# A change to a kernel

A Trainium2 kernel in raw Bass. Each change is traced through the code before it is run; then its result is given, and at the end why.

## The inputs

From the reference program:

~~~python
D_MODEL = 1024
BATCH = 1
SEQ = 512
DEPTH = 2
MEM_LEN = 256
D_MIX = D_MODEL
GLA_WIDTH = 3 * D_MIX // 8
GLA_HEADS = 4
GLA_DV = GLA_WIDTH // GLA_HEADS
GLA_DK = GLA_DV // 2
GLA_RANK = 16
GLA_TAU = 16.0
GLA_CHUNK = 64
DSA_WIDTH = 3 * D_MIX // 8
DSA_DH = 64
DSA_HEADS = DSA_WIDTH // DSA_DH
IDX_HEADS = 8
IDX_DIM = 64
TOPK_MAX = 256
Q_BLOCK = 128
CONV_CH = D_MIX - GLA_WIDTH - DSA_WIDTH
CONV_WIDTH = 31
NUM_BUCKETS = 32
MAX_DISTANCE = 128
X_HEADS = 4
X_DH = 64
N_GROUPS = 4
EXPERTS_PER_GROUP = 4
N_EXPERTS = N_GROUPS * EXPERTS_PER_GROUP
TOPK_EXPERTS = 2
D_EXPERT = 512
NORM_EPS = 1e-6
IN_SIZES = (GLA_HEADS * GLA_DK, GLA_HEADS * GLA_DK, GLA_WIDTH, GLA_RANK, GLA_WIDTH,
            DSA_WIDTH, DSA_WIDTH, DSA_WIDTH, IDX_HEADS * IDX_DIM, IDX_DIM, IDX_HEADS,
            2 * CONV_CH)
D_IN = sum(IN_SIZES)
kernel_name = "hybrid_gla_dsa_conformer_hmoe"
~~~

The reference program's inputs, by name, type and shape:

~~~text
x: float32 [1, 512, 1024]
mem: float32 [1, 256, 1024]
rel_bias: float32 [32, 6]
norm_mix: float32 [2, 1024]
w_in: float32 [2, 1024, 3416]
gla_wa2: float32 [2, 16, 192]
gla_ba: float32 [2, 192]
gla_onorm: float32 [2, 96]
dsa_qnorm: float32 [2, 64]
dsa_knorm: float32 [2, 64]
conv_w: float32 [2, 31, 256]
conv_b: float32 [2, 256]
conv_ln_g: float32 [2, 256]
conv_ln_b: float32 [2, 256]
w_out: float32 [2, 1024, 1024]
norm_x: float32 [2, 1024]
norm_mem: float32 [2, 1024]
w_cq: float32 [2, 1024, 256]
w_ckv: float32 [2, 1024, 512]
x_qnorm: float32 [2, 64]
x_knorm: float32 [2, 64]
w_co: float32 [2, 256, 1024]
norm_ffn: float32 [2, 1024]
w_rg: float32 [2, 1024, 4]
b_rg: float32 [2, 4]
w_re: float32 [2, 1024, 16]
b_re: float32 [2, 16]
w_gate: float32 [2, 16, 1024, 512]
w_up: float32 [2, 16, 1024, 512]
w_down: float32 [2, 16, 512, 1024]
~~~

## The kernel

This version passes the check below. Parts that the changes do not touch are left out, as marked.

~~~python
from contextlib import ExitStack
import concourse.bass as bass
from concourse import mybir
import numpy as np
F32 = mybir.dt.float32
I32 = mybir.dt.int32
U32 = mybir.dt.uint32
U8 = mybir.dt.uint8
F32R = mybir.dt.float32r
ALU = mybir.AluOpType
ACT = mybir.ActivationFunctionType
AX = mybir.AxisListType.X
P = 128
D, S, L, M = 1024, 512, 2, 256
KD = D // P
NT = S // P
# ... lines 17 to 34 left out
SIZES = dict(gq=GH * GK, gk=GH * GK, gv=GH * GV, lr=RANK, gr=GH * GV, dq=AH * AD, dk=AH * AD, dv=AH * AD,
# ... lines 36 to 40 left out
CHUNKS = [
    [(0, COL["ik"], ID), (ID, COL["lr"], RANK), (ID + RANK, COL["iw"], IH)],
    [(0, COL["iq"], IH * ID)],
    [(0, COL["dq"], AH * AD)],
    [(0, COL["dk"], AH * AD)],
# ... lines 46 to 52 left out
def host_constants():
    p, c = np.arange(P)[:, None], np.arange(P)[None, :]
    ident = (p == c).astype(np.float32)
    same_head = (p // 64 == c // 64).astype(np.float32)
    before = (p < c).astype(np.float32)
# ... lines 58 to 68 left out
    cf = np.concatenate([ident, same_head, before, iota, tok, steps, gated], 1)
# ... lines 70 to 98 left out
def program(nc, A, out):
    ctx = ExitStack()
    with ctx:
        def sb(name, shape, dt=F32):
            return ctx.enter_context(nc.sbuf_tensor(name, shape, dt))
# ... lines 104 to 136 left out
        ident, same_head = cf[:, 0:P], cf[:, P:2 * P]
        before, iota = cf[:, 2 * P:3 * P], cf[:, 3 * P:4 * P]
# ... lines 139 to 143 left out
        psw = ctx.enter_context(nc.psum_tensor("ps", [P, 8 * 512], F32))
        ps = [psw[:, 512 * i:512 * i + 512] for i in range(8)]
# ... lines 146 to 151 left out
        s_const, s_tables, s_line, s_toep, s_ones = (ctx.enter_context(nc.semaphore(n)) for n in (
# ... lines 153 to 162 left out
        sN = {n: sem(n) for n in (
            "proj_done", "proj_out", "dots_done", "heads_in", "rests_in",
            "relu_done", "relu_used", "causal_done", "conv_done", "sq_ready", "sum_done", "sums_root", "normed",
# ... lines 166 to 192 left out
        def engine(eng, own):
            def do(ins, mark=None, wait=True):
                s = sN[mark] if mark else own
                count[s] = count.get(s, 0) + 1
                ins.then_inc(s, 1)
                if wait:
                    eng.wait_ge(s, count[s])
            return do
        def root(do, out, src, n, mark, wait=True):
            do(nc.scalar.activation(out, src, ACT.Sqrt, bias=epst[0:out.shape[0], :], scale=1.0 / n), mark, wait=wait)
        def inverse_roots(act, do, banks, n, summed, mark, rows=P, outs=None):
            for m, bank in enumerate(banks):
                act.wait_ge(sN[summed], m + 1)
                do(nc.scalar.activation(ps[bank][0:rows, :], ps[bank][0:rows, :], ACT.Ln, bias=epst[0:rows, :], scale=1.0 / n))
            for m, bank in enumerate(banks):
                out = outs[m][0:rows, :] if outs else ps[bank][0:rows, :]
                do(nc.scalar.activation(out, ps[bank][0:rows, :], ACT.Exp, scale=-0.5), mark, wait=False)
        place = [-(-nc.sbuf_base // 32) * 32]
        def lay(name, shape, dt=F32):
            t = nc.alloc_sbuf_tensor_at(name, shape, dt, offset=place[0])
            place[0] += 4 * int(np.prod(shape[1:]))
            return t
        slots_at = place[0]
        arena = lay("arena", [P, 6 * SLOT])
        place_of_scratch = place[0]
        scratch = lay("scratch", [P, 7680])
        hT = lay("hT", [P, KD, S])
        place_of_mixg = place[0]
        mixg = lay("mixg", [P, GH, S])
        mixr = lay("mixr", [P, 5, S])
        place_of_sel = place[0]
# ... lines 224 to 229 stand in the diff
        wh = [lay(f"head_{n}", [P, c, w], F32R) for n, c, w in KINDS]
        wl = [lay(f"rest_{n}", [P, c, w], F32R) for n, c, w in KINDS]
        xg = lay("xg", [P, D])
        xh, xl = lay("xg_head", [P, KD, P], F32R), lay("xg_rest", [P, KD, P], F32R)
        he = lay("he", [P, F])
        hh, hl = lay("he_head", [P, F // P, P], F32R), lay("he_rest", [P, F // P, P], F32R)
        yb = lay("yb", [P, D])
        behind = place_of_sel + 4 * (3 * S + KD * LOADED[0])
        hot_rows = nc.alloc_sbuf_tensor_at("hot_rows", [P, NT, P], F32, offset=behind)
        hot = nc.alloc_sbuf_tensor_at("hot", [P, NT, P], F32, offset=behind + 4 * NT * P)
        up = 3 * SLOT
        SPLIT = [2, 3, 4, 5]
        iq_head = nc.alloc_sbuf_tensor_at("iq_head", [P, KD, 512], F32R, offset=place_of_scratch + 4 * 3072)
        hT_head = nc.alloc_sbuf_tensor_at("hT_head", [P, KD, S], F32R, offset=x_at)
        hT_rest = nc.alloc_sbuf_tensor_at("hT_rest", [P, KD, S], F32R, offset=slots_at + 4 * (up + 3072))
        w_head = [nc.alloc_sbuf_tensor_at(f"w_head{i}", [P, KD, 512], F32R, offset=at)
                  for i, at in enumerate((slots_at + 4 * (up + 7168), place_of_mixg))]
        w_rest = [nc.alloc_sbuf_tensor_at(f"w_rest{i}", [P, KD, 512], F32R, offset=slots_at + 4 * SLOT * i) for i in range(NSLOT)]
        ya = [[view(arena, at + D * t, D) for t in range(NT)] for at in (2 * SLOT, up + SLOT)]
        last_raw, last_head, last_rest = (w[:, :, :].rearrange("p (c a) n -> p c (a n)", a=2) for w in (raw[0], wh[0], wl[0]))
        w_first = nc.alloc_sbuf_tensor_at("w_first", [P, KD * LOADED[0]], F32, offset=place_of_sel + 4 * 3 * S)
        rsw = rs[:, :, :].rearrange("p n s -> p (n s)")
        line, onehot = view(rsw, 0, 384, rows=AH), view(rsw, 384, 384, rows=NB)
        def chunk_at(n):
            return view(arena, n % NSLOT * SLOT, KD, 512) if n else view(w_first, 0, KD, LOADED[0])
        def load_chunk(sp, l, n):
            w_in = A["w_in"][l:l + 1].rearrange("o (c p) n -> p (o c) n", p=P)
            for dst, col, width in CHUNKS[n]:
                sp.dma_start(chunk_at(n)[:, :, dst:dst + width], w_in[:, :, col:col + width]).then_inc(s_w[n % NSLOT], 16)
        def gather_rows(gp, k, t):
            gp.indirect_dma_start(out=ya[k][t], out_offset=None, in_=yrows,
# ... lines 261 to 285 left out
        def row_root(act, do, t):
            do(nc.scalar.activation(xg[:, :], x[:, t, :], ACT.Square, accum_out=small[:, t:t + 1]))
            root(do, small[:, 4 + t:5 + t], small[:, t:t + 1], D, "rows_root")
        def row_inverse(dve, do, t, mark=None):
            dve.wait_ge(sN["rows_root"], t + 1)
            do(nc.vector.reciprocal(small[:, 12 + t:13 + t], small[:, 4 + t:5 + t]), mark, wait=mark is None)
        def row_out(dve, do, l, t, q, mark):
            dve.wait_ge(sN["rows_tr"], 2 * t + q + 1)
            at = NPC * l + PC["gmix"] + 4 * q
            do(nc.vector.tensor_tensor(hT[:, 4 * q:4 * q + 4, P * t:P * t + P], ps[4 + q][:, :].rearrange("p (c t) -> p c t", t=P),
                                       vecs[:, at:at + 4].unsqueeze(2).to_broadcast([P, 4, P]), ALU.mult), mark, wait=False)
# ... lines 297 to 308 left out
        for l in range(L):
# ... lines 310 to 316 left out
            wide = [rs[:, 0, :], rs[:, 1, :], sq[:, 0, :], sq[:, 1, :]]
            ik2 = sq[:, 1, :]
# ... lines 319 to 334 left out
            dq, dk = view(scratch, 3072, 3, S), view(scratch, 4608, 3, S)
# ... lines 336 to 361 left out
            def OP_BANK(n):
                return (0, 1, 3)[n % 3]
            JOBS = [(0, 0, ID + RANK + IH, "T", "ik", 0)]
            JOBS += [(1, P * i, P, "T", "iq", i) for i in range(4)]
            JOBS += [(2, P * i, P, "T", "dq", i) for i in range(3)] + [(3, P * i, P, "T", "dk", i) for i in range(3)]
            JOBS += [(4, 0, AH * AD, "tok", "dv", i) for i in range(NT)]
            JOBS += [(5, P * i, P, "T", "gq", i) for i in range(2)] + [(5, 2 * P + P * i, P, "T", "gk", i) for i in range(2)]
            BEFORE_STEPS = len(JOBS)
            JOBS += [(6, P * i, P, "T", "ca", i) for i in range(2)] + [(6, CC + P * i, P, "T", "cg", i) for i in range(2)]
            JOBS += [(7, 0, GH * GV, "tok", "gv", i) for i in range(NT)]
            JOBS += [(None, 0, P, "kt", "kt", i) for i in range(2)]
            JOBS += [(8, 0, P, "T", "gr", 0)] + [(None, 0, P, "upd", "upd", c) for c in range(3)]
            JOBS += [(8, P, P, "T", "gr", 1)] + [(None, 0, GV, "o", "o", h) for h in range(2)]
            JOBS += [(8, 2 * P, P, "T", "gr", 2)] + [(None, 0, GV, "o", "o", h) for h in range(2, GH)]
            NJ = len(JOBS)
            def k_of(chunk):
                return chunk % NSLOT
            def chunks_loaded(chunk):
                return 16 * sum(len(CHUNKS[c]) for c in range(k_of(chunk), chunk + 1, NSLOT))
            def done(name):
                return max(n for n, j in enumerate(JOBS) if j[4] == name) + 1
            DEST = dict(iq=lambda i: iq[:, i, :],
                        ca=lambda i: cin[:, i, CW - 1:], cg=lambda i: csig[:, i, :], dq=lambda i: dq[:, i, :],
                        dk=lambda i: dk[:, i, :], dv=lambda i: dv[:, i, :], gq=lambda i: gq[:, i, :],
                        gk=lambda i: gk[:, i, :], gv=lambda i: gv[:, i, :], gr=lambda i: gr[:, i, :],
                        kt=lambda i: kdecT[:, :, i, :])
            AFTER_IDX = done("iq")
            STEPS = [(i, h) for i in range(NT) for h in range(AH)]
# ... lines 390 to 395 stand in the diff
            parts, pace = [], 0.0
            for n in range(BEFORE_STEPS, NJ):
                for c in range(KD if JOBS[n][0] is not None else 1):
                    parts.append((n, c))
            total = sum(LENGTH[JOBS[n][4]] for n, c in parts)
            work_of, left, spent = [], list(parts), 0.0
            for n in range(NS):
                pace += EARLY_US if n < EARLY else (total - EARLY * EARLY_US) / (LAST_FILLED - EARLY)
                mine = []
                while left and (spent < pace or n == NS - 1) and not (JOBS[left[0][0]][4] == "o" and n < FIRST_O):
                    mine.append(left.pop(0))
                    spent += LENGTH[JOBS[mine[-1][0]][4]]
                work_of.append(mine)
            def ended_in(n):
                return [j for j, c in work_of[n] if c == (KD if JOBS[j][0] is not None else 1) - 1]
            def step_of(job):
                return next(n for n in range(NS) if job in ended_in(n))
            PRODUCTS = [None] + [(v, e) for v in range(NLEV) for e in range(2)]
            NP = len(PRODUCTS)
            FACTORED = step_of(done("cg") - 1) + 1
            STATES = step_of(done("upd") - 1) + 1
            FIRST_TAP, LAST_TAP, MEAN = step_of(done("cg") - 1) + 1, 21, 22
            def taps_of(n):
                a, b = (max(0, min(2 * CW, 2 * CW * (m - FIRST_TAP) // (LAST_TAP + 1 - FIRST_TAP))) for m in (n, n + 1))
                return range(a, b)
            def head_rows(h):
                pieces = [(r, 32, (GV * h + r) // P, (GV * h + r) % P) for r in range(0, GV, 32)]
                return [(0, GV, 0, 0)] if h == 0 else [(0, 64, 1, 64), pieces[2]] if h == 2 else pieces
# ... lines 424 to 426 left out
            def _(sp):
# ... lines 428 to 437 left out
                for n in range(NSLOT, len(CHUNKS)):
                    sp.wait_ge(sN["proj_done"], max(m for m, j in enumerate(JOBS) if j[0] == n - NSLOT) + 1)
                    load_chunk(sp, l, n)
                    if n == NSLOT and l == 0:
                        sp.wait_ge(s_line, 2)
                        sp.dma_start(bline.rearrange("(h j) -> h j", j=384), line).then_inc(s_toep, 16)
                        sp.wait_ge(s_toep, 16)
                        sp.dma_start(skew[0:P * AH * 384].rearrange("(p i) -> p i", p=P),
                                     bass.AP(tensor=bline.tensor, offset=0, ap=[[0, P], [1, AH * 384]])).then_inc(s_toep, 16)
                        sp.wait_ge(s_toep, 32)
                        sp.dma_start(bfar[:, :], A["rel_bias"][NB - 1:NB, :].to_broadcast([P, AH]))\
                          .then_inc(s_toep, 16)
                        sp.dma_start(toep[:, :, :], bass.AP(tensor=skew.tensor, offset=P - 1,
                                                            ap=[[AH * 384 - 1, P], [384, AH], [1, 2 * P]])).then_inc(s_toep, 16)
# ... lines 452 to 462 left out
                sp.wait_ge(sN["proj_done"], done("o"))
                sp.dma_start(view(arena, 0, GC, D), w[:, 0:GC, :]).then_inc(sN["wo_in"], 16)
                sp.dma_start(wo[KD - 1], w[:, KD - 1, :]).then_inc(sN["wo_in"], 16)
                sp.wait_ge(sN["proj_done"], NJ)
                sp.dma_start(mem, A["mem"][0].rearrange("(n p) d -> p n d", p=P)).then_inc(sN["mem_in"], 16)
                sp.wait_ge(sN["pv_done"], NS)
                sp.dma_start(wckv, layer("w_ckv").rearrange("o (c p) n -> p (o c) n", p=P)).then_inc(sN["wckv_in"], 16)
                if l == 0:
                    sp.wait_ge(s_zero, 32)
            @block.tensor
            def _(pe):
                if l == 0:
                    pe.wait_ge(s_const, 16)
                    for t in range(NT):
                        row_turned(pe, t)
                        idle_products(2)
                pe.wait_ge(sN["rows_hT"], NT)
                pe.wait_ge(sN["rows_hA"], NT)
                def split_project(n):
                    chunk, col, width, kind, name, i = JOBS[n]
                    wl = w_rest[k_of(chunk)]
                    if chunk == 1:
                        wh = iq_head
                        pe.wait_ge(sN["heads_in"], 3 + i)
                        if i:
                            pe.wait_ge(sN["rests_in"], i)
                    else:
# ... lines 490 to 496 stand in the diff
                        if kind == "T":
                            o, at = ps[n % 2][0:width, :], slice(col, col + width)
                            pairs = ((wh[:, c, at], hT_head[:, c, :]), (wl[:, c, at], hT_head[:, c, :]), (wh[:, c, at], hT_rest[:, c, :]))
                        else:
                            o, at, tile = ps[n % 2][:, 0:width], slice(col, col + width), slice(P * i, P * i + P)
                            pairs = ((hT_head[:, c, tile], wh[:, c, at]), (hT_head[:, c, tile], wl[:, c, at]), (hT_rest[:, c, tile], wh[:, c, at]))
                        for a, (lhs, rhs) in enumerate(pairs):
                            last = nc.tensor.matmul(o, lhs, rhs, start=(c == 0 and a == 0), stop=(c == KD - 1 and a == 2))
                    last.then_inc(sN["proj_done"], 1)
                def project(n, chunks=range(KD)):
                    chunk, col, width, kind, name, i = JOBS[n]
                    k = chunk % NSLOT
                    first = JOBS.index(next(j for j in JOBS if j[0] == chunk))
                    if n == first and 0 in chunks:
                        pe.wait_ge(s_w[k], 16 * sum(len(CHUNKS[c]) for c in range(k, chunk + 1, NSLOT)))
                    if n >= 2 and 0 in chunks:
                        pe.wait_ge(sN["proj_out"], n - 1)
                    w = chunk_at(chunk)
                    if chunk == 1 or chunk in SPLIT:
                        split_project(n)
                        return
                    for c in chunks:
                        if kind == "T":
                            last = nc.tensor.matmul(ps[n % 2][0:width, :], w[:, c, col:col + width], hT[:, c, :],
                                                    start=(c == 0), stop=(c == KD - 1))
                        else:
                            last = nc.tensor.matmul(ps[n % 2][:, 0:width], hT[:, c, P * i:P * i + P],
# ... lines 524 to 571 left out
                            k = lev[v % 2][r, h // 2, P * c:P * c + P]
                            q = k.rearrange("p (n w) -> p n w", w=2 * HALVES[v])[:, :, HALVES[v]:]
                            last = nc.tensor.matmul(o, k, q, start=True, stop=True)
                    last.then_inc(sN["lev_mm"], 1)
                for n in range(done("ik") + 1):
                    project(n)
                if l == 0:
                    pe.wait_ge(s_tables, 64)
                    nc.tensor.matmul(ps[4][0:AH, 0:384], small[0:NB, 56:56 + AH], onehot, start=True, stop=True)\
                      .then_inc(s_line, 1)
                pe.wait_ge(sN["proj_out"], done("ik"))
                for i in range(2):
                    nc.tensor.matmul(ps[6 + i][:, :], wa2[:, i, :], lrT, start=True, stop=True).then_inc(sN["a_done"], 1)
                for i in range(NT):
                    last = nc.tensor.transpose(ps[5][:, (RANK + IH) * i:(RANK + IH) * (i + 1)], lrwT[:, P * i:P * i + P],
                                               ident[0:RANK + IH, 0:RANK + IH])
                last.then_inc(sN["iw_t"], 1)
                for n in range(done("ik") + 1, AFTER_IDX):
                    project(n)
                pe.wait_ge(sN["proj_out"], AFTER_IDX)
                pe.wait_ge(sN["sig_abs"], 2)
                pe.wait_ge(sN["iw_out"], 1)
                for n, (i, h) in enumerate(DOTS):
                    if n >= 4:
                        pe.wait_ge(sN["relu_done"], n - 3)
                    r = pair_rows(h, ID)
                    nc.tensor.matmul(ps[4 + n % 4][:, 0:P * (i + 1)], iq[r, h // 2, P * i:P * i + P],
# ... lines 599 to 605 stand in the diff
                for n in range(6):
                    project(AFTER_IDX + 1 + n)
                    head_sum(n)
                for n in range(AFTER_IDX + 7, BEFORE_STEPS):
                    project(n)
                pe.wait_ge(sN["normed"], 6)
                pe.wait_ge(sN["proj_out"], done("dv"))
                def logits(n):
                    i, h = STEPS[n]
                    r = pair_rows(h, AD)
                    if n >= 2:
                        pe.wait_ge(sN["lg_out"], n - 1)
                    nc.tensor.matmul(ps[4 + n % 2][:, 0:P * (i + 1)], dq[r, h // 2, P * i:P * i + P],
                                     dk[r, h // 2, 0:P * (i + 1)], start=True, stop=True).then_inc(sN["lg_done"], 1)
                def turn(n):
                    i, h = STEPS[n]
                    pe.wait_ge(sN["p_norm"], n + 1)
                    if n >= 2:
                        pe.wait_ge(sN["pt_out"], n - 1)
                    for j in range(i + 1):
                        last = nc.tensor.transpose(ps[6 + n % 2][:, P * j:P * j + P], lg[:, n % 2, P * j:P * j + P], ident)
                    last.then_inc(sN["pt_done"], 1)
                def values(n):
                    i, h = STEPS[n]
                    pe.wait_ge(sN["pt_out"], n + 1)
                    if h == 0 and i:
                        pe.wait_ge(sN["tile_out"], i)
# ... lines 633 to 687 left out
            def _(act):
                do = engine(act, ca_)
                if l == 0:
                    act.dma_start(cf[:, :], A["cf"]).then_inc(s_const, 16)
# ... lines 692 to 697 left out
                def evacuate(n):
                    chunk, col, width, kind, name, i = JOBS[n]
                    act.wait_ge(sN["proj_done"], n + 1)
                    if kind == "o":
                        for r, rows, c, at in head_rows(i):
                            last = nc.scalar.activation(mixg[at:at + rows, c, :], ps[n % 2][r:r + rows, :], ACT.Copy)
                        last.then_inc(sN["proj_out"], 1)
                        if i:
                            act.wait_ge(sN["proj_out"], n + 1)
                            do(nc.scalar.activation(wide[i - 1], mixg[:, i - 1, :], ACT.Square), "squares", wait=False)
                        return
                    if kind == "upd":
                        act.wait_ge(sN["at_zero"], 2)
                        src = ps[n % 2][:, 0:384].rearrange("p (i d) -> p i d", i=2)
                        for e in range(2):
                            at = (slice(64 * e, 64 * e + GK), slice(0, 2), slice(GV * e, GV * e + GV))
                            last = nc.scalar.activation(st[at[0], i, at[1], at[2]], src[at], ACT.Copy)
# ... lines 715 to 720 left out
                    nc.scalar.activation(DEST[name](i), src, ACT.Copy, scale=scale).then_inc(sN["proj_out"], 1)
# ... lines 722 to 724 left out
                def rows_head():
# ... lines 726 to 729 left out
                    for c in (slice(0, 4), slice(4, KD)):
                        nc.scalar.activation(hT_head[:, c, :], hT[:, c, :], ACT.Copy).then_inc(sN["heads_in"], 1)
                def iq_heads():
                    act.wait_ge(s_w[1], chunks_loaded(1))
                    for i in range(4):
                        at = slice(P * i, P * i + P)
                        nc.scalar.activation(iq_head[:, :, at], chunk_at(1)[:, :, at], ACT.Copy).then_inc(sN["heads_in"], 1)
                def chunk_head(m):
                    chunk, w = SPLIT[m], LOADED[SPLIT[m]]
                    act.wait_ge(s_w[k_of(chunk)], chunks_loaded(chunk))
                    if m == 1:
                        act.wait_ge(sN["dots_done"], len(DOTS))
                    if m >= 2:
                        act.wait_ge(sN["proj_done"], done(("dq", "dk")[m - 2]))
                    nc.scalar.activation(w_head[m % 2][:, :, 0:w], chunk_at(chunk)[:, :, 0:w], ACT.Copy).then_inc(sN["heads_in"], 1)
                rows_head()
                iq_heads()
                act.wait_ge(sN["proj_done"], 1)
                nc.scalar.activation(lrwT, ps[0][ID:ID + RANK + IH, :], ACT.Copy)
                for r in range(0, P, ID):
                    last = nc.scalar.activation(ik2[r:r + ID, :], ps[0][0:ID, :], ACT.Copy)
                last.then_inc(sN["proj_out"], 1)
                evacuate(done("ik"))
                chunk_head(0)
                for i in range(2):
                    act.wait_ge(sN["a_done"], i + 1)
                    act.wait_ge(sN["sig_abs"], i + 4)
                    do(nc.scalar.activation(ld[:, i, :], b[:, i, :], ACT.Abs))
                    do(nc.scalar.activation(ld[:, i, :], ld[:, i, :], ACT.Exp, scale=-1.0))
                    do(nc.scalar.activation(ld[:, i, :], ld[:, i, :], ACT.Ln, bias=ones[:, 0:1]), "sig_ln")
                for n in range(done("ik") + 1, AFTER_IDX):
                    evacuate(n)
                act.wait_ge(sN["b_ready"], 2)
                for n, (i, h) in enumerate(DOTS):
                    act.wait_ge(sN["dots_done"], n + 1)
                    if n >= 4:
                        act.wait_ge(sN["relu_used"], n - 3)
                    nc.scalar.activation(relu[:, n % 4, 0:P * (i + 1)], ps[4 + n % 4][:, 0:P * (i + 1)], ACT.Relu,
                                         scale=ID ** -0.5).then_inc(sN["relu_done"], 1)
                chunk_head(1)
                for n in range(6):
                    evacuate(AFTER_IDX + n)
# ... lines 772 to 778 stand in the diff
                evacuate(AFTER_IDX + 6)
                for n in range(6):
                    act.wait_ge(sN["sum_done"], n + 1)
                    e, by = (epsq, float(AD)) if n < 3 else (epst, 1.0)
                    do(nc.scalar.activation(ps[QK_SUMS[n]], ps[QK_SUMS[n]], ACT.Ln, bias=e[:, :], scale=by / AD))
                evacuate(AFTER_IDX + 7)
                for n in range(6):
                    do(nc.scalar.activation(ps[QK_SUMS[n]], ps[QK_SUMS[n]], ACT.Exp, scale=-0.5), "sums_root", wait=False)
                for n in range(AFTER_IDX + 8, BEFORE_STEPS):
                    evacuate(n)
                def exps(n):
                    i, h = STEPS[n]
                    act.wait_ge(sN["lg_out"], n + 1)
                    s = lg[:, n % 2, 0:P * (i + 1)]
                    nc.scalar.activation(s, s, ACT.Exp, bias=small[:, 8 + n % 2:9 + n % 2],
                                         accum_out=small[:, 10 + n % 2:11 + n % 2]).then_inc(sN["exp_done"], 1)
                def turned(n):
                    i, h = STEPS[n]
                    act.wait_ge(sN["pt_done"], n + 1)
                    if n >= 2:
                        act.wait_ge(sN["pv_done"], n - 1)
                    nc.scalar.activation(pT[:, n % 2, 0:P * (i + 1)], ps[6 + n % 2][:, 0:P * (i + 1)], ACT.Copy)\
                      .then_inc(sN["pt_out"], 1)
                def tile_output(i):
                    act.wait_ge(sN["pv_done"], AH * (i + 1))
                    nc.scalar.activation(mixr[:, 0:3, P * i:P * i + P], ps[3][:, 0:3 * P].rearrange("p (c t) -> p c t", t=P),
                                         ACT.Copy).then_inc(sN["tile_out"], 1)
                def level_decays(v):
# ... lines 807 to 810 left out
                    do(nc.scalar.activation(d[:, :, :half], d[:, :, :half], ACT.Exp, scale=-1.0), "lev_e", wait=False)
                exps(0)
                for n in range(NS):
# ... lines 814 to 818 left out
                    if n == FACTORED:
                        act.wait_ge(sN["el_done"], 1)
                        do(nc.scalar.activation(kdec, kdec, ACT.Exp, scale=-1.0), "decays", wait=False)
                        do(nc.scalar.activation(qexp, b, ACT.Exp), "decays", wait=False)
# ... lines 823 to 827 left out
                for i in range(2):
                    act.wait_ge(sN["cen_done"], i + 1)
                    do(nc.scalar.activation(csq[:, i, :], mixr[:, 3 + i, :], ACT.Square), "squares", wait=False)
                tile_output(NT - 1)
                for j in range(GC):
                    act.wait_ge(sN["osum"], j + 1)
                    do(nc.scalar.activation(ps[4 + j], ps[4 + j], ACT.Ln, bias=epst[:, :], scale=1.0 / GV), wait=False)
                act.wait_ge(sN["conv_sums"], 2)
                do(nc.scalar.activation(ps[2], ps[2], ACT.Ln, bias=epst[:, :], scale=1.0 / CC))
                for j in range(GC):
                    do(nc.scalar.activation(wide[j], ps[4 + j], ACT.Exp, scale=-0.5), "roots", wait=False)
                do(nc.scalar.activation(ps[2], ps[2], ACT.Exp, scale=-0.5), "roots", wait=False)
                act.wait_ge(sN["proj_out"], NJ)
                for j in range(GC):
                    do(nc.scalar.activation(gr[:, j, :], gr[:, j, :], ACT.Silu), "gr_ready", wait=False)
                for i in range(2):
                    act.wait_ge(sN["cnorm"], i + 1)
                    do(nc.scalar.activation(mixr[:, 3 + i, :], mixr[:, 3 + i, :], ACT.Silu, scale=pc("clg", i), bias=pc("clb", i)), "gr_ready",
                       wait=False)
            @block.vector
            def _(dve):
                do = engine(dve, cv_)
                if l == 0:
# ... lines 851 to 854 left out
                    dve.wait_ge(s_const, 16)
# ... lines 856 to 866 left out
                def rows_rests(c):
                    do(nc.vector.tensor_tensor(hT_rest[:, c, :], hT[:, c, :], hT_head[:, c, :].bitcast(F32), ALU.subtract), "sig_abs", wait=False)
# ... lines 869 to 871 left out
                do(nc.vector.tensor_tensor(w_rest[1][:, :, 0:P], chunk_at(1)[:, :, 0:P], iq_head[:, :, 0:P].bitcast(F32), ALU.subtract), "sig_abs",
                   wait=False)
# ... lines 874 to 884 left out
                for i in range(2):
                    dve.wait_ge(sN["sig_ln"], i + 1)
                    do(nc.vector.scalar_tensor_tensor(b[:, i, :], b[:, i, :], 0.0, ld[:, i, :], ALU.min, ALU.subtract))
# ... lines 888 to 909 left out
                for n in range(6):
                    t = (dq if n < 3 else dk)[:, n % 3, :]
                    dve.wait_ge(sN["sums_root"], n + 1)
                    do(nc.vector.scalar_tensor_tensor(t, t, pc("dqn" if n < 3 else "dkn"), ps[QK_SUMS[n]][:, :], ALU.mult, ALU.mult),
# ... lines 914 to 941 left out
                def differences(v):
# ... lines 943 to 946 left out
                    do(nc.vector.tensor_tensor(halves(lev[v % 2], half), bv, bv[:, :, half - 1:half].to_broadcast([P, 2 * S // (2 * half), 2 * half]),
                                               ALU.subtract), "lev_d")
# ... lines 949 to 968 left out
                def decay_to_end():
                    dve.wait_ge(sN["proj_out"], done("cg"))
                    bc = halves(b, P // 2)
                    do(nc.vector.tensor_tensor(halves(kdec, P // 2), bc, bc[:, :, P - 1:P].to_broadcast([P, 2 * NT, P]), ALU.subtract), "el_done")
# ... lines 973 to 1002 left out
                    if n == STATES:
                        states()
                    for m in taps_of(n):
                        conv_tap(m)
                    if n == LAST_TAP:
                        do(nc.vector.memset(small[:, 60:61], 0.0), "conv_done")
                dve.wait_ge(sN["conv_sums"], 1)
                for i in range(2):
                    do(nc.vector.scalar_tensor_tensor(mixr[:, 3 + i, :], ps[2], -1.0 / CC, mixr[:, 3 + i, :], ALU.mult, ALU.add), "cen_done")
                for j in range(GC):
                    dve.wait_ge(sN["roots"], j + 1)
                    do(nc.vector.scalar_tensor_tensor(mixg[:, j, :], mixg[:, j, :], pc("onorm", j), wide[j], ALU.mult, ALU.mult))
                dve.wait_ge(sN["roots"], GC + 1)
                for i in range(2):
                    do(nc.vector.tensor_tensor(mixr[:, 3 + i, :], mixr[:, 3 + i, :], ps[2], ALU.mult), "cnorm")
                for j in range(GC):
                    dve.wait_ge(sN["gr_ready"], j + 1)
                    do(nc.vector.tensor_tensor(mixg[:, j, :], mixg[:, j, :], gr[:, j, :], ALU.mult), "odone")
            @block.gpsimd
            def _(gp):
                do = engine(gp, cp_)
                def iq_rest(i):
                    at = slice(P * i, P * i + P)
                    gp.wait_ge(sN["heads_in"], 3 + i)
                    nc.gpsimd.tensor_tensor(w_rest[1][:, :, at], chunk_at(1)[:, :, at], iq_head[:, :, at].bitcast(F32), ALU.subtract)\
                      .then_inc(sN["rests_in"], 1)
                def chunk_rest(m):
                    gp.wait_ge(sN["heads_in"], 7 + m)
# ... lines 1031 to 1036 stand in the diff
                if l == 0:
                    gp.wait_ge(s_toep, 64)
                for i in range(NT):
                    gp.wait_ge(sN["relu_used"], IH * (i + 1))
# ... lines 1041 to 1048 stand in the diff
                    gp.wait_ge(sN["lev_e"], v + 1)
                    d = halves(lev[v % 2], half)[:, :, :half]
                    do(nc.gpsimd.tensor_tensor(d, halves(gk, half)[:, :, :half], d, ALU.mult), "lev_k")
                for n, (i, h) in enumerate(STEPS):
                    if n >= 2:
                        gp.wait_ge(sN["lg_out"], n - 1)
                    if h == 0:
                        gp.wait_ge(sN["sel_done"], i + 1)
                    near = 2 if i else 1
                    w0 = P * (i + 1 - near)
                    if w0:
                        do(nc.gpsimd.tensor_scalar(bm[:, n % 2, 0:w0], sel[:, i, 0:w0], bfar[:, h:h + 1], None, ALU.add))
                    do(nc.gpsimd.tensor_tensor(bm[:, n % 2, w0:P * (i + 1)], sel[:, i, w0:P * (i + 1)],
                                               toep[:, h, 2 * P - P * near:2 * P], ALU.add), "bm_done")
                    if n == 1:
                        gp.wait_ge(sN["proj_out"], done("gk"))
                        do(nc.gpsimd.memset(AT, 0.0), "at_zero")
                        do(nc.gpsimd.tensor_tensor(lev[1], gq, gk, ALU.mult), "lev_k")
                    if n >= 4 and n % 2 == 0 and (n - 4) // 2 < NLEV:
                        level_keys((n - 4) // 2)
                    if n == STATES - 1:
                        gp.wait_ge(sN["proj_done"], done("kt"))
                        do(nc.gpsimd.memset(st, 0.0), "at_zero")
            def part(q, j):
                n = KINDS[q][1] // 2
                return slice(n * j, n * j + n)
            def split(q, j, n):
                return (s_split[q], 2 * n + j) if q < 2 else (s_split[3 - j], n)
# ... lines 1077 to 1094 left out
            def weights_head(act, q, n, before):
                for j in range(2):
# ... lines 1097 to 1099 left out
                    nc.scalar.activation(wh[q][:, part(q, j), :], raw[q][:, part(q, j), :], ACT.Copy).then_inc(s_head[q], 1)
            def weights_rest(dve, q, j, n):
                dve.wait_ge(s_head[q], 2 * n + j)
                c = part(q, j)
                nc.vector.tensor_tensor(wl[q][:, c, :], raw[q][:, c, :], wh[q][:, c, :].bitcast(F32), ALU.subtract).then_inc(s_split[q], 1)
            def rows_head(act, half, n, again=True):
# ... lines 1106 to 1108 left out
                for c in range(4 * half, 4 * half + 4):
                    last = nc.scalar.activation(xh[:, c, :], ps[4 + half][:, P * (c % 4):P * (c % 4) + P], ACT.Copy, scale=pc("gffn", c))
                last.then_inc(sN["blk_xh"], 1)
            def rows_rest(dve, half, n):
                dve.wait_ge(sN["blk_xh"], 2 * n - 1 + half)
                for c in range(4 * half, 4 * half + 4):
                    last = nc.vector.scalar_tensor_tensor(xl[:, c, :], ps[4 + half][:, P * (c % 4):P * (c % 4) + P], pc("gffn", c),
                                                          xh[:, c, :].bitcast(F32), ALU.mult, ALU.subtract)
# ... lines 1117 to 1157 left out
            def _(pe):
# ... lines 1159 to 1195 left out
                def head_sums(n):
                    pe.wait_ge(sN["sq_ready"], NORMS + n + 1)
                    nc.tensor.matmul(ps[X_SUMS[n]], same_head, sq[:, n % 2, :], start=True, stop=True)\
# ... lines 1199 to 1325 left out
            def _(act):
# ... lines 1327 to 1329 left out
                def squares(m, rows, t):
                    do(nc.scalar.activation(xn[:, m % 2, :], rows[:, t, :], ACT.Square, accum_out=small[:, m - MM:m - MM + 1]))
# ... lines 1332 to 1339 left out
                def head_squares(n, src):
# ... lines 1341 to 1343 left out
                    do(nc.scalar.activation(sq[:, n % 2, :], src, ACT.Square), "sq_ready", wait=False)
                for n in range(3):
                    head_squares(n, ps[(4, 2, 3)[n]])
                for n in range(3):
                    act.wait_ge(sN["sum_done"], NORMS + n + 1)
                    do(nc.scalar.activation(wide[n], ps[X_SUMS[n]], ACT.Ln, bias=epst[:, :], scale=1.0 / XD), wait=False)
                lns = count[ca_]
                for n in range(3):
                    act.wait_ge(ca_, lns - 2 + n)
                    do(nc.scalar.activation(wide[n], wide[n], ACT.Exp, scale=-0.5), "sums_root", wait=False)
                act.wait_ge(sN["cp_done"], 4)
                do(nc.scalar.activation(cv, ps[5].rearrange("p (i n) -> p i n", i=2), ACT.Copy), "cp_out", wait=False)
# ... lines 1356 to 1364 left out
                def turned(t):
# ... lines 1366 to 1368 left out
                    do(nc.scalar.activation(cpT[t % 2].rearrange("p j h t -> p (j h t)"), psw[:, 6 * 512:8 * 512], ACT.Copy), "c_pto", wait=False)
                def tile_output(t):
# ... lines 1371 to 1373 left out
                    do(nc.scalar.activation(coT[t % 2], ps[0][:, 2 * P * (t % 2):2 * P * (t % 2) + 2 * P].rearrange("p (c t) -> p c t", t=P),
                                            ACT.Copy), "c_o", wait=False)
                def row_squares(t):
                    act.wait_ge(sN["x_cross"], 2 * t + 2)
                    do(nc.scalar.activation(xnf[t], x[:, t, :], ACT.Square, accum_out=small[:, 44 + t:45 + t]))
                def first_head(j):
                    act.wait_ge(s_raw[0][j], 16)
                    nc.scalar.activation(wh[0][:, part(0, j), :], raw[0][:, part(0, j), :], ACT.Copy).then_inc(s_head[0], 1)
# ... lines 1382 to 1401 left out
                for t in range(NT):
                    do(nc.scalar.activation(xnf[t], x[:, t, :], ACT.Copy, scale=small[:, 52 + t:53 + t]), "f_xn", wait=False)
                act.wait_ge(sN["r_lin"], 1)
                do(nc.scalar.activation(rout[:, :, 24:28], rout[:, :, 24:28], ACT.Exp), "r_exp", wait=False)
# ... lines 1406 to 1410 left out
            def _(dve):
# ... lines 1412 to 1519 left out
                do(V.tensor_tensor(R(24, 28), R(0, 4), spread(R(40, 41), 4), ALU.subtract))
                do(V.tensor_tensor(R(44, 45), R(43, 44), R(42, 43), ALU.subtract), "r_lin")
# ... lines 1522 to 1524 left out
                for t in range(NT):
                    do(V.tensor_scalar(one_first[:, t, :], iota, rout[:, t, 100:101], rout[:, t, 80:81], ALU.is_equal, ALU.mult),
                       "r_one" if t == NT - 1 else None, wait=False)
# ... lines 1528 to 1536 left out
                w = sq[0:1, :, :].rearrange("p a b -> p (a b)")[:, 0:NBC * E].rearrange("p (b e) -> p b e", e=E)
# ... lines 1538 to 1543 left out
                do(V.tensor_tensor(exc, cum, nbk, ALU.subtract))
# ... lines 1545 to 1568 left out
            def _(gp):
                for t in range(NT):
                    gp.wait_ge(s_hr[t], 16)
                gp.wait_ge(sN["slots_done"], 1)
                gp.indirect_dma_start(out=xg[:, :], out_offset=None, in_=hrows,
# ... lines 1574 to 1609 left out
            def _(gp):
                def gather():
                    gp.indirect_dma_start(out=xg[:, :], out_offset=None, in_=hrows,
                                          in_offset=bass.IndirectOffsetOnAxis(ap=idx[:, :], axis=0)).then_inc(s_ga[l], 16)
                def rest(n):
                    gp.wait_ge(s_head[2], 2 * n)
                    c = part(2, 0)
                    nc.gpsimd.tensor_tensor(wl[2][:, c, :], raw[2][:, c, :], wh[2][:, c, :].bitcast(F32), ALU.subtract)\
                      .then_inc(s_split[3], 1)
                def rows(n, copied):
                    gp.wait_ge(sN["x_free"], n - 1)
                    gp.nop(nofuse=True)
                    nc.gpsimd.tensor_copy(idx[:, :], slot_tok[:, bass.ds(n - 1, 1)]).then_inc(sN["idx"], 1)
                    gp.wait_ge(sN["idx"], copied)
                    gp.nop(nofuse=True)
                    gather()
                with gp.Fori(1, last_two_out(gp)) as k:
                    rows(k + 2, k)
                    rest(k)
                last, second_last = block_count(gp), last_two_out(gp)
                rest(second_last)
                gp.wait_ge(s_head[2], 2 * last)
                c = part(2, 0)
                nc.gpsimd.tensor_tensor(last_rest[:, c, :], last_raw[:, c, :], last_head[:, c, :].bitcast(F32), ALU.subtract)\
                  .then_inc(s_split[3], 1)
                gp.wait_ge(s_ys, 16 * last)
                gp.wait_ge(*split(2, 1, second_last))
                gp.wait_ge(s_used[1], last)
                gp.nop(nofuse=True)
                for t in range(NT):
                    gather_rows(gp, LOW, t)
                    gather_rows(gp, HIGH, t)
# ... lines 1642 to 1725 left out
            def _(act):
# ... lines 1727 to 1730 left out
                def h_head(n):
                    act.wait_ge(sN["blk_htr"], n)
                    nc.scalar.activation(hh[:, :, :], ps[6][:, :].rearrange("p (c t) -> p c t", t=P), ACT.Copy)                          .then_inc(sN["blk_hh"], 1)
                def outputs(n):
                    act.wait_ge(s_used[2], n)
                    act.wait_ge(s_ys, 16 * n)
                    nc.scalar.activation(yb[:, 0:512], ps[2][:, :], ACT.Copy).then_inc(sN["y_read"], 1)
# ... lines 1738 to 1740 left out
                def second_half(do, t):
                    act.wait_ge(sN["rows_tr"], 2 * t + 2)
                    at = NPC * (l + 1) + PC["gmix"]
                    for c in range(4, KD):
                        ins = nc.scalar.activation(hT[:, c, P * t:P * t + P], ps[5][:, P * (c - 4):P * (c - 4) + P], ACT.Copy,
                                                   scale=vecs[:, at + c:at + c + 1])
                    do(ins, "rows_hA", wait=False)
# ... lines 1748 to 1754 left out
                nc.scalar.activation(hot[:, :, :], ps[7].rearrange("p (t n) -> p t n", n=P), ACT.Copy).then_inc(sN["hot_in"], 1)
# ... lines 1756 to 1770 left out
                for j in range(2):
                    act.wait_ge(s_raw[0][j], 16 * last + 16)
                    nc.scalar.activation(last_head[:, part(2, j), :], last_raw[:, part(2, j), :], ACT.Copy).then_inc(s_head[2], 1)
# ... lines 1774 to 1779 left out
                for q in range(2):
                    act.wait_ge(s_used[2], last + q)
                    nc.scalar.activation(yb[:, 512 * q:512 * q + 512], ps[2 + q], ACT.Copy).then_inc(sN["y_read"], 1)
                if l + 1 < L:
                    do = engine(act, ca_)
                    for t in range(NT):
# ... lines 1786 to 1789 left out
                        if t < 2:
                            act.wait_ge(sN["rows_inv"], t + 1)
                            do(nc.scalar.activation(xn[:, t % 2, :], x[:, t, :], ACT.Copy, scale=small[:, 12 + t:13 + t]), "rows_xn", wait=False)
                    second_half(do, NT - 1)
            @block.vector
            def _(dve):
                dve.sem_inc(sN["y_read"], 2)
                def h_rest(n):
                    dve.wait_ge(sN["blk_hh"], n)
                    nc.vector.tensor_tensor(hl[:, :, :], ps[6][:, :].rearrange("p (c t) -> p c t", t=P), hh[:, :, :].bitcast(F32),
                                            ALU.subtract).then_inc(sN["blk_hl"], 1)
# ... lines 1801 to 1816 left out
                def gates_made(do):
# ... lines 1818 to 1837 left out
                    do(V.tensor_scalar(R(147, 148), R(141, 142), first_of_last, None, ALU.subtract))
                    do(V.scalar_tensor_tensor(early.unsqueeze(2), R(147, 148), 0.0, gates[:, :, 1:2], ALU.is_lt, ALU.mult))
                    for t in range(NT):
                        do(V.tensor_scalar(hot_rows[:, t, :], iota, rout[:, t, 147:148], None, ALU.is_equal),
                           "hot_one" if t == NT - 1 else None, wait=False)
# ... lines 1843 to 1856 left out
                def scaled(do, t):
# ... lines 1858 to 1860 left out
                    do(nc.vector.tensor_scalar(xn[:, t % 2, :], x[:, t, :], small[:, 12 + t:13 + t], None, ALU.mult), "rows_xn", wait=False)
                def rest_last(c):
                    nc.vector.tensor_tensor(last_rest[:, c, :], last_raw[:, c, :], last_head[:, c, :].bitcast(F32), ALU.subtract)\
# ... lines 1864 to 1907 left out
~~~

## The check

Each version is built for the chip and then run in the instruction-level simulator with its race detector on. The run must end, and the outputs must be finite and agree with the reference within bounds. A version can fail by a data race, a semaphore race, a deadlock, NaN or inf, wrong values, a read of memory that it has not written, or a refusal by the build. The simulator fills memory that was never written with NaN and refuses most reads of bytes that still belong to an earlier tile. The race detector takes semaphore waits and drains, with what follows from them, as order. Queue order serves between TensorE's matmuls and transposes, except in the row-tile case below; on another engine it does not order a compute instruction's write after an earlier compute instruction's read, whatever the distance. It also counts as data races, when nothing orders them, two engines on one PSUM bank and 32-partition quadrant, reads included; two matmuls from different row tiles of one tiling mode into one bank and quadrant; and two Pool instructions in which different Q7 cores both read or both write the same 16 partitions, the cores being counted from each operand's start partition. A wait on an engine's compute instruction covers its earlier compute instructions. Most reads of SBUF or PSUM bytes last written under another tensor's name are refused, padding included.

## Change 1, to the kernel above

~~~diff
--- before.py
+++ after.py
@@ -224,6 +224,10 @@
         sel = lay("sel", [P, NT, S])
         sq = lay("sq", [P, 2, S])
         rs = lay("rs", [P, 2, S])
+        sq_at = place_of_sel + 4 * NT * S
+        sq_head = nc.alloc_sbuf_tensor_at("sq_head", [P, 2, S], F32R, offset=sq_at + 4 * 2 * S)
+        sq_rest = nc.alloc_sbuf_tensor_at("sq_rest", [P, 2, S], F32R, offset=sq_at)
+        same_head_r = nc.alloc_sbuf_tensor_at("same_head_r", [P, P], F32R, offset=place_of_scratch + 4 * 2048)
         KINDS = (("w_gate", KD, F), ("w_up", KD, F), ("w_down", F // P, D))
         place[0] = slots_at + 3 * 4 * SLOT
         raw = [view(arena, i * SLOT, c, w) for i, (_, c, w) in enumerate(KINDS)]
@@ -390,6 +394,7 @@
             NS = len(STEPS)
             DOTS = [(i, h) for i in range(NT) for h in range(IH)]
             QK_SUMS = [2, 3, 4, 5, 6, 7]
+            SQ_R = [6, 7, 8, 10, 11, 12]
             NORMS = len(QK_SUMS)
             LENGTH = dict(ca=0.87, cg=0.87, gr=0.87, gv=0.65, kt=0.6, upd=0.7, o=1.5)
             EARLY, EARLY_US, LAST_FILLED, FIRST_O = 4, 6.5, 22, 18
@@ -490,7 +495,7 @@
                         m = SPLIT.index(chunk)
                         wh = w_head[m % 2]
                         pe.wait_ge(sN["heads_in"], 7 + m)
-                        pe.wait_ge(sN["rests_in"], 4 + m)
+                        pe.wait_ge(sN["rests_in"], (4, 5, 9, 13)[m])
                     for c in range(KD):
                         if name == "iq" and i == 0 and c % 4 == 0:
                             pe.wait_ge(sN["sig_abs"], 3 if c else 2)
@@ -599,7 +604,9 @@
                                      ik2[r, 0:P * (i + 1)], start=True, stop=True).then_inc(sN["dots_done"], 1)
                 def head_sum(n):
                     pe.wait_ge(sN["sq_ready"], n + 1)
-                    nc.tensor.matmul(ps[QK_SUMS[n]][:, :], same_head, sq[:, n % 2, :], start=True, stop=True)\
+                    nc.tensor.matmul(ps[QK_SUMS[n]][:, :], same_head_r[:, :], sq_head[:, n % 2, :], start=True, stop=False)
+                    pe.wait_ge(sN["rests_in"], SQ_R[n])
+                    nc.tensor.matmul(ps[QK_SUMS[n]][:, :], same_head_r[:, :], sq_rest[:, n % 2, :], start=False, stop=True)\
                       .then_inc(sN["sum_done"], 1)
                 project(AFTER_IDX)
                 pe.wait_ge(sN["relu_done"], len(DOTS))
@@ -772,7 +779,8 @@
                     act.wait_ge(sN["proj_out"], AFTER_IDX + n + 1)
                     if n >= 2:
                         act.wait_ge(sN["sum_done"], n - 1)
-                    do(nc.scalar.activation(sq[:, n % 2, :], (dq if n < 3 else dk)[:, n % 3, :], ACT.Square), "sq_ready", wait=False)
+                    do(nc.scalar.activation(sq[:, n % 2, :], (dq if n < 3 else dk)[:, n % 3, :], ACT.Square))
+                    do(nc.scalar.activation(sq_head[:, n % 2, :], sq[:, n % 2, :], ACT.Copy), "sq_ready", wait=False)
                     if n == 2:
                         chunk_head(2)
                 chunk_head(3)
@@ -1031,6 +1039,9 @@
                     k, w = k_of(SPLIT[m]), LOADED[SPLIT[m]]
                     nc.gpsimd.tensor_tensor(w_rest[k][:, :, 0:w], chunk_at(SPLIT[m])[:, :, 0:w], w_head[m % 2][:, :, 0:w].bitcast(F32),
                                             ALU.subtract).then_inc(sN["rests_in"], 1)
+                if l == 0:
+                    gp.wait_ge(s_const, 16)
+                nc.gpsimd.tensor_copy(same_head_r[:, :], same_head)
                 for i in range(1, 4):
                     iq_rest(i)
                 chunk_rest(0)
@@ -1041,8 +1052,17 @@
                     s = sel[:, i, P * i:P * i + P]
                     do(nc.gpsimd.affine_select(out=s, in_=s, pattern=[[-1, P]], compare_op=ALU.is_ge, fill=NEG, base=0,
                                                channel_multiplier=1), "causal_done")
-                for m in range(1, len(SPLIT)):
-                    chunk_rest(m)
+                def square_rest(n):
+                    gp.wait_ge(sN["sq_ready"], n + 1)
+                    nc.gpsimd.tensor_tensor(sq_rest[:, n % 2, :], sq[:, n % 2, :], sq_head[:, n % 2, :].bitcast(F32), ALU.subtract)\
+                      .then_inc(sN["rests_in"], 1)
+                chunk_rest(1)
+                for n in range(3):
+                    square_rest(n)
+                chunk_rest(2)
+                for n in range(3, 6):
+                    square_rest(n)
+                chunk_rest(3)
                 def level_keys(v):
                     half = HALVES[v]
                     gp.wait_ge(sN["proj_out"], done("gk"))
~~~

### Trace

1. The hunks in the diff's order.
- Layout: `sq_head` (F32R, 2·S) at `sq_at + 4*2*S`, `sq_rest` (F32R, 2·S) at `sq_at`, and `same_head_r` (F32R, 128 columns) at float 2048 of `scratch`.
- `SQ_R = [6, 7, 8, 10, 11, 12]`: wait values on `rests_in`.
- `split_project`: its `rests_in` waits become (4, 5, 9, 13).
- `head_sum`: two F32R matmuls into bank `QK_SUMS[n]` in place of one fp32 matmul, with a `rests_in` wait between them.
- ACT: a waited `Square` into `sq`, then a Copy into `sq_head` that carries `sq_ready`.
- Pool: copies `same_head` to `same_head_r`, after `s_const` in layer 0.
- Pool: `square_rest` interleaved with `chunk_rest(1..3)`.

2. Addresses. `sel` is `[P, NT, S]`, 2048 floats, at `place_of_sel`. `sq` follows with 1024 floats and `rs` with 1024. So `sq_at` is the base of `sq`, `sq_rest` lies exactly on `sq`, and `sq_head` lies exactly on `rs`. No space is added. `same_head_r` covers scratch floats 2048 to 2175; `dq` and `iq_head` both start at 3072, so neither meets it. What occupies 2048 to 3071 early in the block is in left-out lines and is not decided here.

3. Operand legality. The Pool operands are all in SBUF, the new matmul operands are SBUF and the outputs PSUM. Both operands of each new matmul are F32R, written as F32R by ACT or Pool. Output width is 512 fp32, one bank, which the Trainium skill's PSUM page sets as the limit. `sq_head` is read back through `.bitcast(F32)`, like `w_head`. `same_head` holds 0 and 1, so its F32R copy is exact. The head plus the rest reproduces the square to far better than one rounded operand would. This closes.

4. Is `rests_in` counted correctly? Pool increments it as follows: `iq_rest(1..3)` give 1 to 3, `chunk_rest(0)` gives 4, `chunk_rest(1)` 5, `square_rest(0..2)` 6, 7, 8, `chunk_rest(2)` 9, `square_rest(3..5)` 10, 11, 12, `chunk_rest(3)` 13. `SQ_R` and (4, 5, 9, 13) match these. Only Pool increments it on the printed lines, in order.

5. Could the new waits form a cycle? First trip: PE runs `project(AFTER_IDX)` (dq0), then dq1, then `head_sum(0)` waits for `sq_ready` 1 and `rests_in` 6. Pool needs `heads_in` 8, from ACT's `chunk_head(1)`, issued before the loop, and `sq_ready` 1, from ACT after evacuating dq0. Pool also needs `s_toep` 64 and `relu_used` 32; neither depends on `head_sum`. Trip n=2: ACT waits `sum_done` 1, already met, gives `sq_ready` 3, then runs `chunk_head(2)` (`heads_in` 9) once dq is projected. PE's dk0 needs `rests_in` 5, met before 6. Trip n=3: Pool passes `chunk_rest(2)` on `heads_in` 9, then `sq_ready` 4, giving 10. Last trip: dv0 needs 9, `head_sum(5)` needs `sq_ready` 6 and 12. ACT reaches n=5 on `sum_done` 4. Then `chunk_head(3)` releases 13 for chunk 5. No cycle is found.

6. Reuse of `sq` and `sq_rest`. Pool subtracts in place, element by element, each core on its own partitions. At n=2 ACT rewrites slot 0 after `sum_done` 1, carried by the second matmul of `head_sum(0)`. PE had waited `sq_ready` 1 and `rests_in` 6, so ACT's earlier Copy read, Pool's read and write, and both matmul reads are ordered before. Square to Copy on ACT is held by the wait in `do`. Names: Pool reads `sq` bytes written as `sq`; PE reads `sq_rest` bytes written as `sq_rest`. The earlier use `ik2 = sq[:, 1, :]` ends with `dots_done` at `len(DOTS)`, awaited in `chunk_head(1)`. This closes.

7. `same_head_r` before its first read. Its copy has no increment of its own. PE's project(AFTER_IDX) waits `rests_in` 4, an increment by a later Pool instruction, and a wait covers earlier ones of that engine. The write is thus ordered before `head_sum(0)`.

8. PSUM. Between the two matmuls of a group PE only waits, so no other start clears the bank. ACT's `Ln` reads the bank after `sum_done`, now on the second matmul. Banks 4 to 7 are freed by `relu_done` before the loop. Closed.

9. `sq_head` on `rs`: is anything in `rs` still in use at n=0? In layer 0, `line, onehot = view(rsw, 0, 384, rows=AH), view(rsw, 384, 384, rows=NB)` live there. `line` is rows 0 to 5, floats 0 to 383, inside `sq_head[:, 0, :]`. `onehot` is read by PE's table matmul, before the projections that ACT awaits through `proj_done`; that read is ordered. `line` is read by a DMA: `sp.dma_start(bline.rearrange(...), line).then_inc(s_toep, 16)`, after `sp.wait_ge(s_line, 2)`.

10. Which waits carry that DMA's completion? The printed ones are SP's `s_toep` 16 and 32, and Pool's `gp.wait_ge(s_toep, 64)`. The Trainium skill's DMA page says the data movement is known finished only by the full completion count. ACT must therefore reach one of these by a chain before the first Copy into `sq_head`.

11. ACT's chain up to n=0. Through Pool: `evacuate(AFTER_IDX)` needs `proj_done` for dq0, which needs `rests_in` 4 from `chunk_rest(0)`. That instruction precedes `gp.wait_ge(s_toep, 64)`, so nothing passes. `rests_in` 5 and above come after it, but PE first needs 5 for dk0 and first meets 6 in `head_sum(0)`, which itself waits for this Copy's `sq_ready` 1.

12. Through SP: `chunk_head(1)` waits for the load of chunk 3. `up = 3*SLOT` with `hT_rest` at `up + 3072`, and three `raw` slots, point to NSLOT = 3. Then chunk 3 is loaded at `n == NSLOT`, and `load_chunk(sp, l, n)` stands before the `line` DMA. The chunk 4 load stands behind `s_toep` 32, but ACT awaits it only in `chunk_head(2)`, after n=2. With NSLOT = 2 the chunk 3 load would follow the toep waits and order it; the constant itself is not printed.

13. Through DVE: ACT waits `b_ready` 2 and `relu_used` up to 28. These would carry the order if DVE awaited `causal_done` or `s_toep` before or between the relu uses; the lines of those uses (within 888 to 909) are left out, and so are others before them. No printed wait shows it. In the earlier code, the first printed later write of `rs` was `wide[...]` in the attention steps, long after Pool's `s_toep` wait had reached everyone, so no such wait was needed.

14. Consequence: in layer 0 at n=0, ACT's Copy writes rows 0 to 5, floats 0 to 383, while nothing printed orders SP's DMA read of the same bytes before it. The Copy at n=1 touches floats 512 onward, beyond `line`. Layer 1 has no such DMA.

15. Weighing. Counts, cycles, in-place reuse, names and banks hold. The one open access is the first `sq_head` Copy against the `line` DMA. For these two accesses the detector counts only waits and drains, with what follows from them, as order, so the DMA's likely early finish does not help. The forecast is a data race, with the doubt left to NSLOT and the left-out DVE waits.

Verdict before the run: it fails with a data race (chance of passing: 30 in 100).

### Result

The version failed with a data race.

~~~text
RaceCondition: Single-core race (core 0)
WRITE(sq_head_57) without proper synchronization with prior op READ(rs_56) that updates bias_moves to 16, but this WRITE only waited on bias_moves >= 0. The prior op is SDMA packets on HWDGE queue of SP (qSPDynamicHW) engines 0,1,2,3,4,5 (#13 on engine 0).
Prior Instruction I-102 :  SP DMACopy wait:S[line_done]>=2 out=[dt.float32@bias_line_set:[[384, 6], [1, 384]]] in=[dt.float32@rs_56_set:[[1024, 6], [1, 384]]] queue=qSPDynamicHW mode=Copy oob_is_err=True cce_op=AluOpType.bypass single_packet=False ant_dge_precooked=True  update:S[bias_moves]+=16
Current Instruction I-1557 : ACT Activation wait:S[act_chain]>=9 out=[dt.float32r@sq_head_57_set:[[1024, 128], [1, 512]]] in=[dt.float32@sq_55_set:[[1024, 128], [1, 512]], 0, 1, 0] func=ActivationFunctionType.Copy  update:S[sq_ready]++1
~~~

## Trying a fix

Steps 9 to 14 found this: I-1557, ACT's first Copy into `sq_head` (on `rs`), overwrites `line`, which SP's DMA I-102 still reads, waiting `bias_moves` (`s_toep`) >= 0. ACT must wait for that DMA's full 16, in layer 0, before the Copy.

~~~diff
--- before.py
+++ after.py
@@ -775,4 +775,6 @@
                                          scale=ID ** -0.5).then_inc(sN["relu_done"], 1)
                 chunk_head(1)
+                if l == 0:
+                    act.wait_ge(s_toep, 16)
                 for n in range(6):
                     evacuate(AFTER_IDX + n)
~~~

Count 16 means the `line` DMA is complete; SP issues the later `s_toep` increments only after its own wait for 16, so they cannot falsify ACT's wait. SP needs `s_line` 2, likely reached before the dots reuse bank 4, so no cycle appears. `onehot` was already ordered through PE. The remaining doubt is a hidden fault after this Copy, mainly an unprinted tenant of scratch floats 2048 to 2175 under `same_head_r`. Chance of passing: 80 in 100.

The patched version failed with a data race.

~~~text
RaceCondition: Single-core race (core 0)
WRITE(same_head_r_59) without proper synchronization with prior op READ(rest_w_gate_63) which is PE instruction #2630, but this WRITE is only synchronized with PE instructions through #2622.
Prior Instruction I-4641 :  PE Matmult out=[dt.float32@ps_set+1024:[[4096, 128], [1, 512]]] in=[dt.float32r@rest_w_gate_63_set+2048:[[4096, 128], [1, 512]], dt.float32r@he_head_70_set+256:[[512, 128], [1, 128]]] start_tensor_calc=False stop_tensor_calc=False tile_size=(128, 128) tile_position=(0, 0) 
Current Instruction I-7791 :  PL TensorCopy out=[dt.float32r@same_head_r_59_set:[[128, 128], [1, 128]]] in=[dt.float32@cf_set+128:[[1250, 128], [1, 128]]] 
~~~

### A second try, on top of the first

The first fault is gone; one that it hid now shows. In layer 1 Pool's TensorCopy I-7791 writes `same_head_r` while PE's #2630 (I-4641) may still read `rest_w_gate`; Pool is synchronized through #2622 only. #2630 takes `he_head` and adds into float 1024 of `ps`, bank 2: by `last_rest`, the down product of layer 0's last block. Its float 2048 of `wl[0]`, likely laid from the start of scratch, is where `same_head_r` begins. The change's copy waits only for `s_const`, and only in layer 0. ACT waits `s_used[2]` at `last` and `last + 1` before copying banks 2 and 3, so its later `heads_in` increments carry the order. `iq_rest(1)` awaits `heads_in` 4: the copy belongs after that loop, before `chunk_rest(0)` raises `rests_in` to 4.

~~~diff
--- before.py
+++ after.py
@@ -1044,7 +1044,7 @@
                 if l == 0:
                     gp.wait_ge(s_const, 16)
-                nc.gpsimd.tensor_copy(same_head_r[:, :], same_head)
                 for i in range(1, 4):
                     iq_rest(i)
+                nc.gpsimd.tensor_copy(same_head_r[:, :], same_head)
                 chunk_rest(0)
                 if l == 0:
~~~

Pool now writes `same_head_r` after `heads_in` 4 to 6, hence after ACT's evacuation of the last down product. PE still awaits `rests_in` 4 before `head_sum(0)`, and that later Pool increment covers the copy. No count changes and no wait is added, so no new cycle. Layer 0 already ran past these lines. What remains is another layer 1 access in left-out lines, such as a tenant of the same scratch bytes. Chance of passing: 86 in 100.

The patched version passed the check.

Both races are gone in a passing run, and each patch removed its own; the patched version was not run on a chip. It cures: two F32R sums stay. It gives up overlap: in layer 0 ACT's first evacuation and Square also wait, and the `same_head_r` copy follows three `iq_rest` calls. The start of `wl[0]`, when `s_line` reaches 2 and which matmuls raise `s_used[2]` remain guesses at left-out lines. The order that the second try draws from ACT's waits rests on the last of these; the passing run agrees with it.

## Why change 1 failed

The deciding rule for the first fault is the check's: only waits and drains, with what follows from them, are order. Before the change the printed writers of `rs` came behind Pool's wait for the full `s_toep` count.

The second fault falls under the same rule across layers: a compute instruction that is a buffer's first writer in a layer must be ordered, by waits or drains and what follows from them, after the compute instructions and DMAs that read the buffer in the layer before. Passing through layer 0 shows nothing about that. Before the change Pool's first printed instruction of the block, in `iq_rest(1)`, stood behind `heads_in`; the `tensor_copy`, which has no wait of its own in layer 1, was put in front of it.

On a chip nothing orders either pair, so both hazards are real: a late DMA would read squares as bias rows, and a matmul still running could read the mask as weight rests. The DMA is issued long before, so damage there is unlikely in practice; not run.

The trace in hindsight. Steps 9 to 11 and 14 decided the first failure. Step 6's reuse of `sq` and the banks and counts are not contradicted by the patched version, which keeps those lines.

Step 12 took NSLOT = 3 from the layout, since the constant is not printed, and step 13 left the DVE waits open because their lines are left out. The result settles both: neither chain carried the order.

Step 15 is wrong in "The one open access": the `same_head_r` copy raced as well. Step 2 left the tenant of those scratch floats undecided "early in the block", and step 7 checked the copy against its later reader alone; neither asked who in the previous layer read the bytes last.

To carry over. When a new tensor is laid over an old buffer, list the DMAs that read or write the old bytes as well as the engine uses, those of the previous layer included, and find the wait or drain, or the chain of them, that brings each one's completion, for a DMA the full semaphore count, to the new writer.
